# A change to a kernel

A Trainium2 kernel in raw Bass. Each change is traced through the code before it is run; then its result is given, and at the end why.

## The inputs

From the reference program:

~~~python
D_MODEL = 1024
BATCH = 1
SEQ = 512
DEPTH = 2
N_MIXERS = 2
N_A_LAYERS = (DEPTH + 1) // 2
N_B_LAYERS = DEPTH // 2
ATT_HEADS = 16
ATT_KV_HEADS = 4
HEAD_DIM = D_MODEL // ATT_HEADS
GROUP = ATT_HEADS // ATT_KV_HEADS
IDX_HEADS = 8
IDX_DIM = 64
TOPK_MAX = 256
Q_BLOCK = 128
ROPE_THETA = 10000.0
Q_COLS = ATT_HEADS * HEAD_DIM
KV_COLS = ATT_KV_HEADS * HEAD_DIM
IQ_COLS = IDX_HEADS * IDX_DIM
IK_COLS = IDX_DIM
IW_COLS = IDX_HEADS
IN_COLS = Q_COLS + 2 * KV_COLS + IQ_COLS + IK_COLS + IW_COLS
RWKV_HEAD = 64
RWKV_HEADS = D_MODEL // RWKV_HEAD
DECAY_LORA = 64
ICL_LORA = 64
GATE_LORA = 160
LNX_EPS = 64e-5
D_FF = 4 * D_MODEL
NORM_EPS = 1e-6
DEPTH_2 = 1
MIX_WIDTH = D_MODEL
CONV_WIDTH = MIX_WIDTH // 2
CONV_GROUPS = 8
CONV_K = 3
MLSTM_HEADS = 4
MLSTM_V_DIM = (MIX_WIDTH - CONV_WIDTH) // MLSTM_HEADS
MLSTM_QK_DIM = MLSTM_V_DIM // 2
CHUNK = 128
D_FF_2 = 2816
FFN_RESIDUAL_SCALE = 0.5
EPS = 1e-6
NEG_INF = -1e30
W_IN_COLS = sum(IN_SIZES)
def setup_inputs(seed=0):
    out = dict(first_inputs(seed))
    for name, value in second_inputs(seed + 1).items():
        if name != "x":
            out[name + "_2"] = value
    return out
def setup_inputs(seed=0):
    import zlib
    import numpy as np
    out = dict(_drawn_inputs(seed))
    spreads = {}
    factors = {'rwkv_w1': 6.418,
     'rwkv_w2': 6.699,
     'rwkv_lnx_w': 4.32,
     'rwkv_lnx_b': 3.651,
     'conv_b_2': 4.972,
     'gate_i_bias_2': 8.0,
     'mlstm_norm_2': 3.249,
     'norm_ffn2_post_2': 3.633}
    for name, (base, spread) in spreads.items():
        noise = np.random.default_rng([zlib.crc32(name.encode()), seed]).standard_normal(out[name].shape)
        drawn = base * np.exp(spread * noise) if base else spread * noise
        out[name] = __import__('jax').numpy.asarray(drawn.astype(out[name].dtype))
    for name, factor in factors.items():
        out[name] = (out[name] * factor).astype(out[name].dtype)
    return out
~~~

## The kernel

This version passes the check below. Parts that the changes do not touch are left out, as marked.

~~~python
import numpy as np
from contextlib import ExitStack
from itertools import chain
import concourse.bass as bass
from concourse import mybir
from concourse.alu_op_type import AluOpType as ALU
F32 = mybir.dt.float32
F32R = mybir.dt.float32r
I32 = mybir.dt.int32
ACT = mybir.ActivationFunctionType
AX = mybir.AxisListType
P = 128
T = 512
D = 1024
KT = D // P
NB = T // P
HD = 64
# ... lines 18 to 22 left out
BASE = 1 << SEED
TOPK = min(256, T // 4)
D_FF, D_FF2 = 4 * D, 2816
Q_COLS, KV_COLS, IQ_COLS, IK_COLS, IW_COLS = 1024, 256, 512, 64, 8
# ... lines 27 to 89 left out
    def tick(self, *events):
        self.n += self.step
        for e in events:
            assert e not in self.value, e
            self.value[e] = self.n
        return self.sem, self.step
    def at(self, event):
        return self.sem, self.value[event] if event in self.value else self.told[event] if self.told else 1
    def now(self):
        return self.sem, self.n
# ... lines 100 to 102 left out
    def take(self, use, keep=False):
        self.turn = (self.turn + 1) % 8
        while self.turn in self.kept:
            self.turn = (self.turn + 1) % 8
        if keep:
            self.kept.add(self.turn)
        self.holder[use] = self.turn
        return self.turn
    def give(self, use):
        self.kept.discard(self.holder[use])
# ... lines 113 to 125 left out
        self.mix_loaded = new("mix_consts_loaded", 16)
# ... lines 127 to 135 left out
        self.h_hi = new("h_hi_written")
        self.squared = new("squared")
        self.root = new("root_taken")
# ... lines 139 to 145 left out
        self.h_lo = new("h_lo_written")
        self.ssq = new("ssq_added")
        self.rstd = new("rstd_ready")
        self.diag = new("rstd_diagonal")
        self.rb = new("rstd_row_kept")
        self.vector_step = new("vector_step")
# ... lines 152 to 169 left out
        self.bias = new("bias_ready")
# ... lines 171 to 173 left out
        self.recip = new("sums_inverted")
# ... lines 175 to 179 left out
        self.v_kept = new("v_kept")
# ... lines 181 to 184 left out
        self.f_out = new("ffn_out_kept")
        self.normed = new("post_normed")
        self.rw_h = new("rwkv_h")
        self.mixed = new("mixed_with_shift")
# ... lines 189 to 216 left out
        self.gate = new("gate_kept")
        self.mix_kept = new("mixer_kept")
        self.gate_act = new("gate_rows_activated")
        self.row_turned = new("rows_turned")
        self.row = new("rows_ready")
        self.sig = new("o_gated")
        self.mx_scored = new("mixer_scored")
        self.mx_score = new("mixer_scores_kept")
        self.picked = new("row_picked")
        self.mx_arg = new("exponent_argument")
        self.mx_exp = new("exponential")
        self.mx_masked = new("exponential_masked")
        self.weight = new("weighted")
        self.mx_sum = new("values_summed")
        self.num = new("numerator_kept")
        self.head = new("head_ready")
# ... lines 233 to 238 left out
        self.bank = Banks([self.ctx.enter_context(nc.psum_tensor(f"bank{i}", [P, T], F32)) for i in range(8)])
# ... lines 240 to 243 left out
        self.stat = self.sb("stat", [P, 6, NB])
# ... lines 245 to 249 left out
        self.scratch = [self.sb(f"scratch{i}", [P, T]) for i in range(6)]
        self.squares = self.scratch[0:4]
# ... lines 252 to 262 left out
    def sb(self, name, shape, dt=F32, ctx=None, **kw):
        return (ctx or self.ctx).enter_context(self.nc.sbuf_tensor(name, shape, dt, **kw))
    def constants(self, group, ctx=None, **kw):
        t = self.sb(f"const_{group}", [P, sum(_CONST[n].shape[1] for n in GROUPS[group])], F32, ctx, **kw)
        at = 0
# ... lines 268 to 272 left out
    def c(self, name, rows=P):
        return self.consts[name][0:rows, :]
    def vec(self, name, j):
        return self.vecs[:, VAT[name] + j:VAT[name] + j + 1]
# ... lines 277 to 280 left out
        self.Hh = self.sb(f"h_hi{n}", [P, KT, T], F32R, self.op_ctx)
        self.Hl = self.sb(f"h_lo{n}", [P, KT, T], F32R, self.op_ctx)
# ... lines 283 to 360 left out
        for n, (rows, at, nk, cols, width, src) in enumerate(parts):
# ... lines 362 to 374 left out
        name, _, cut = k.pieces[i]
# ... lines 376 to 395 left out
        name, _, cut = k.pieces[i]
# ... lines 397 to 418 left out
def take(k, use, signal, event, keep=False):
    b = k.bank.take(use, keep)
    if b in k.bank.free:
        freed_by, freed_at = k.bank.free[b]
        k.pe.wait_ge(*freed_by.at(freed_at))
    k.bank.frees(use, signal, event)
    return k.bank[use]
# ... lines 426 to 437 left out
def linear_tensor(k, stage, name, kt_all, groups, xh, xl, x_signal, x_event, freed_by, after_strip=None, after_piece=None):
    pe, s, strips, n_pieces = k.pe, k.s, 0, 0
    for cg in range(groups):
        outs = [take(k, (stage, 4 * cg + o), *freed_by(4 * cg + o), keep=True) for o in range(4)]
        for k0 in range(0, kt_all, 4):
            nk = min(4, kt_all - k0)
            i, wh, wl = take_weights(k, name)
            for o in range(4):
                for kt in range(k0, k0 + nk):
                    if o == 0 and cg == 0:
                        pe.wait_ge(*x_signal.at(x_event(kt)))
                    w = slice((kt - k0) * 512 + o * P, (kt - k0) * 512 + o * P + P)
                    mm = mm3(pe, outs[o][:, :], wh[:, w], wl[:, w], xh[:, kt, :], xl[:, kt, :], kt == 0, kt == kt_all - 1)
                events = [(stage, 4 * cg + o)] if k0 + nk == kt_all else []
                if o == 3:
                    events += [("piece", i), (stage, "x", cg, k0)]
                if events:
                    mm.then_inc(*s.linear.tick(*events))
                if k0 + nk == kt_all:
                    k.bank.give((stage, 4 * cg + o))
                if after_strip:
                    after_strip(strips)
                strips += 1
            if after_piece:
                after_piece(n_pieces)
            n_pieces += 1
# ... lines 464 to 507 left out
        scale = k.vec("final_norm", j) if g else 1.0
# ... lines 509 to 515 left out
def add_square(k, engine, adder, stage, j, gained=False):
# ... lines 517 to 549 left out
    k.dve.tensor_tensor(k.diag[:, :, :], k.c("ident").unsqueeze(1).to_broadcast([P, NB, P]),
                        k.stat[:, row, :].unsqueeze(2).to_broadcast([P, NB, P]),
                        ALU.mult).then_inc(*k.s.diag.tick(stage))
# ... lines 553 to 559 left out
    k.dve.tensor_copy(k.rb, k.bank[stage, "rstd"][:, :]).then_inc(*k.s.rb.tick(stage))
# ... lines 561 to 579 left out
    ident = k.c("ident")
# ... lines 581 to 635 left out
    sb = lambda n, sh, dt=F32: k.sb(n, sh, dt, ctx)
    k.rope_t = sb("rope", [P, 2 * T])
    k.Q, k.K, k.V = sb("q_t", [P, KT, T]), sb("k_t", [P, 2, T]), sb("v", [P, NB, KV_COLS])
# ... lines 639 to 683 left out
def index_step_tensor(k, step):
# ... lines 685 to 687 left out
    p0 = HD * (h % 2)
# ... lines 689 to 734 left out
UNITS = [(q, b) for q in range(KT) for b in range(NB)]
RECIP, TURNED, SUMMED = 1, 3, 4
def attention_tensor(k):
    pe, s, N = k.pe, k.s, len(UNITS)
    sums = [take(k, ("o", q), s.h_lo, ("wo", q), keep=True) for q in range(2)]
    for n in range(N + SUMMED):
        if n < N:
# ... lines 742 to 744 left out
            for u in range(2):
                out = take(k, ("logits", n, u), s.shifted, (n, u))
                rows = slice(HD * u, HD * u + HD)
# ... lines 748 to 776 left out
def attention_vector(k):
    dve, s, N = k.dve, k.s, len(UNITS)
# ... lines 779 to 807 left out
def attention_scalar(k):
    act, s, N = k.act, k.s, len(UNITS)
    for n in range(N + SUMMED):
        if n < N:
            w = WIDTH[UNITS[n][1]]
            for u in range(2):
# ... lines 814 to 817 left out
                act.activation(p, p, ACT.Exp, bias=k.small[:, n % 8, 0, u:u + 1], scale=-1.0,
                               accum_out=k.small[:, n % 8, 1, u:u + 1]).then_inc(*s.exp.tick((n, u)))
# ... lines 820 to 840 left out
def dsa_tensor(k):
# ... lines 842 to 844 left out
    for kt in range(KT):
        pe.wait_ge(*s.h_lo.at(("dsa", kt)))
        w = slice(kt * 136, kt * 136 + P)
        mm = mm3(pe, out[:, :], wh[:, w], wl[:, w], k.Hh[:, kt, :], k.Hl[:, kt, :], kt == 0, kt == KT - 1)
# ... lines 849 to 851 left out
    for kt in range(KT):
        w = slice(kt * 136 + IW_COLS, kt * 136 + IW_COLS + P)
        mm = mm3(pe, out[:, :], wh[:, w], wl[:, w], k.Hh[:, kt, :], k.Hl[:, kt, :], kt == 0, kt == KT - 1)
# ... lines 855 to 860 left out
        mm = pe.transpose(out[:, 32 * t:32 * t + 32], k.rel[0][quad, t * P:t * P + P], k.c("ident")[quad, quad])
# ... lines 862 to 873 left out
    for g in range(2):
        outs = [take(k, ("dsa", ("q", 4 * g + o)), s.rope_raw, ("q", 4 * g + o), keep=True) for o in range(4)]
# ... lines 876 to 896 left out
    for k0 in range(0, KT, 4):
# ... lines 898 to 904 left out
        for t in range(NB):
            for kt in range(k0, k0 + 4):
                w, ts = slice((kt - k0) * 512 + KV_COLS, (kt - k0) * 512 + 512), slice(t * P, t * P + P)
# ... lines 908 to 919 left out
def dsa_scalar(k):
# ... lines 921 to 945 left out
    for t in range(NB):
# ... lines 947 to 949 left out
        act.activation(k.V[:, t, :], k.bank["dsa", "v", t][:, 0:KV_COLS], ACT.Copy,
                       scale=k.stat[:, 0, t:t + 1]).then_inc(*s.v_kept.tick(("dsa", t)))
# ... lines 952 to 1008 left out
    name, at = GAIN[stage]
# ... lines 1010 to 1018 left out
def out_proj_vector(k, stage, then, o, before=None):
# ... lines 1020 to 1029 left out
def mlp_tensor(k, l):
    s, stage = k.s, f"mlp{l}"
    def rstd(n):
# ... lines 1033 to 1041 left out
def mlp_vector(k, l, then):
    dve, s, stage = k.dve, k.s, f"mlp{l}"
    def rstd(n):
# ... lines 1045 to 1065 left out
def mlp_scalar(k, l, then):
    act, s, stage = k.act, k.s, f"mlp{l}"
    def root(n):
        if n == 0:
            root_scalar(k, stage)
# ... lines 1071 to 1088 left out
    k.Y = k.sb(f"f_out{tag}", [P, KT, T], F32, ctx)
def gate_of(o):
    return o // 4 * 2 + o % 2, o % 4 // 2
def ffn_tensor(k, tag):
    s, stage = k.s, f"ffn{tag}"
    def rstd(n):
# ... lines 1095 to 1109 left out
        linear_tensor(k, ("f_out", tag, g), "ffn_out", nu, 2, k.Fh, k.Fl, s.u_lo, lambda kt: (tag, g, kt),
                      lambda o: (s.f_out, (tag, g, o)))
    post_norm_tensor(k, "post" + tag)
def ffn_vector(k, tag, x_event, then):
    dve, s, stage = k.dve, k.s, f"ffn{tag}"
    def rstd(n):
# ... lines 1116 to 1157 left out
def ffn_scalar(k, tag, then):
    act, s, stage = k.act, k.s, f"ffn{tag}"
    def root(n):
        if n == 0 and tag == "1":
            final_norm_scalar(k)
        elif n == 0:
            root_scalar(k, stage)
# ... lines 1165 to 1186 left out
def final_norm_vector(k, n):
    dve, s, st = k.dve, k.s, k.stat
    if n == 1:
        sums = k.bank["ffn1", "ssq"][:, 0:2 * NB].rearrange("p (r t) -> p r t", r=2)
# ... lines 1191 to 1197 left out
        dve.tensor_tensor(st[:, 3, :], st[:, 2, :], st[:, 0, :], ALU.mult).then_inc(*s.rstd.tick("both"))
# ... lines 1199 to 1222 left out
        dve.scalar_tensor_tensor(out=r[:, :], in0=k.Y[:, j, :], scalar=k.vec(name, j), in1=k.bank[stage, "rstd"][:, :],
                                 op0=ALU.mult, op1=ALU.mult).then_inc(*s.normed.tick((stage, j)))
# ... lines 1225 to 1250 left out
def mixed(k, mix):
# ... lines 1252 to 1254 left out
    k.R, k.K, k.V = sbr("rw_r", [P, KT, T]), sbr("rw_k", [P, KT, T]), sbr("rw_v", [P, NB, D])
# ... lines 1256 to 1273 left out
    for c, at in ((W_, 0), (A_, HD)):
# ... lines 1275 to 1323 left out
def rwkv_tensor(k):
# ... lines 1325 to 1328 left out
    for g in range(2):
        outs = [take(k, ("rwkv_v", g, t), s.v_kept, ("rwkv", g, t), keep=True) for t in range(NB)]
        for k0 in range(0, KT, 4):
            i, wh, wl = take_weights(k, "v")
            for kt in range(k0, k0 + 4):
# ... lines 1334 to 1336 left out
                for t in range(NB):
                    ts = slice(t * P, t * P + P)
# ... lines 1339 to 1391 left out
def rwkv_scalar(k, mlp_stage):
# ... lines 1393 to 1414 left out
    def keep(stage, name, dst):
        def evacuate(o):
            act.wait_ge(*s.linear.at((stage, o)))
            act.activation(dst[:, o, :], k.bank[stage, o][:, :], ACT.Copy).then_inc(*s.r_kept.tick((name, o)))
            if name == "k":
# ... lines 1420 to 1422 left out
                act.activation(k.scratch[o % 6][:, :], k.K[:, o, :], ACT.Square,
                               scale=k.vec("rwkv_k_k", o)).then_inc(*s.k_sq.tick(o))
# ... lines 1425 to 1447 left out
    for _ in range(4):
        cut_lo(k, min(k.turn("pool", "k") + 1, last))
def core_memory(k, ctx):
    sb = lambda n, sh: k.sb(n, sh, F32, ctx)
# ... lines 1452 to 1481 left out
    for _, n in sorted(((i + 0.5) / steps, n) for n, (_, steps) in enumerate(parts) for i in range(steps)):
        next(parts[n][0], None)
    for part, _ in parts:
        for _ in part:
# ... lines 1486 to 1500 left out
def core_tensor(k):
# ... lines 1502 to 1504 left out
    def head(j):
# ... lines 1506 to 1511 left out
        for _ in range(8):
# ... lines 1513 to 1532 left out
    def gram(j, n):
        left, right, _ = grams(k, j)[n]
        outs = [take(k, ("gram", j, u, n), s.masked, (j, u, n)) for u in range(2)]
        for t in range(NB):
            for u in range(2):
                hs, ts = slice(HD * u, HD * u + HD), slice(t * P, t * P + P)
# ... lines 1539 to 1558 left out
    def invert(j):
        LT, IX, XT = k.LT[j % 2], k.IX[j % 2], k.XT[j % 3]
        for lv in range(SEED, LEVELS + 1):
            for u in range(2):
# ... lines 1563 to 1566 left out
                if lv < LEVELS:
                    out = take(k, ("lx", j, lv, u), s.mx, (j, lv, u))
                    for t in range(NB):
                        ts = slice(t * P, t * P + P)
# ... lines 1571 to 1648 left out
        k.g2_piece, _, _ = take_weights(k, "g2")
# ... lines 1650 to 1652 left out
    mm = pe.matmul(out[:, :], g2[0:32, D + j * P:D + j * P + P], k.SG[0:32, 1, :], start=False, stop=True)
# ... lines 1654 to 1658 left out
def core_vector(k):
# ... lines 1660 to 1665 left out
        at = VAT[name]
# ... lines 1667 to 1672 left out
    def head(j):
        bt, end, mid = k.BT[j % 2], k.PE_[j % 4], k.PM[j % 4]
        K, R = k.K[:, j, :], k.R[:, j, :]
# ... lines 1676 to 1727 left out
        dve.tensor_tensor(k.KD[j % 2], K, DC, ALU.mult).then_inc(*s.prep.tick(("kt", j)))
# ... lines 1729 to 1796 left out
        for _ in range(2 * (KT - 1)):
# ... lines 1798 to 1801 left out
def core_scalar(k):
# ... lines 1803 to 1809 left out
    def head(j):
# ... lines 1811 to 1830 left out
        act.activation(DC, DC, ACT.Exp, scale=-1.0).then_inc(*s.exps.tick(("e2", j)))
        for _ in range(11):
# ... lines 1833 to 1842 left out
        for _ in range(7):
# ... lines 1844 to 1891 left out
def invert_blocks(k, j):
# ... lines 1893 to 1901 left out
    for r in range(1, BASE - 1):
        rows, right = slice(0, r), slice(r + 1, BASE)
# ... lines 1904 to 1911 left out
def core_sync(k):
    sp, s = k.sp, k.s
    N = 2 * NB
    def diagonal(name, b):
        rows = k.io[name][b * BASE:(b + 1) * BASE, :]
        return rows.rearrange("r (n c) -> n r c", n=N)[:, :, b * BASE:(b + 1) * BASE]
    def blocks(ap, b):
        return ap[b * N:(b + 1) * N, :].rearrange("n (r c) -> n r c", c=BASE)
# ... lines 1920 to 1951 left out
def rwkv_out_vector(k):
    dve, s = k.dve, k.s
    def lower(j):
        dve.wait_ge(*s.h_hi.at(("rwkv_wo", j)))
        dve.tensor_tensor(k.Hl[:, j, :], k.scratch[j % 6][:, :], k.Hh[:, j, :], ALU.subtract).then_inc(*s.h_lo.tick(("rwkv_wo", j)))
    for j in range(KT):
# ... lines 1958 to 1967 left out
        dve.tensor_tensor(by_chunk(o), by_chunk(o), k.V[:, :, j * P:(j + 1) * P], ALU.mult).then_inc(*s.mixed.tick(("gated", j)))
        if j:
            lower(j - 1)
    lower(KT - 1)
    dve.wait_ge(*s.x_back.at("x"))
    linear_vector(k, KT, 2, lambda o: out_proj_vector(k, "rwkv_wo", "mlp1", o))
def rwkv_out_scalar(k):
# ... lines 1975 to 1977 left out
    for j in range(KT):
        act.wait_ge(*s.mixed.at(("gated", j)))
        act.activation(k.Hh[:, j, :], k.scratch[j % 6][:, :], ACT.Copy).then_inc(*s.h_hi.tick(("rwkv_wo", j)))
    linear_scalar(k, "rwkv_wo", KT, 2, lambda o: out_proj_scalar(k, "rwkv_wo", "mlp1", o))
def rwkv_out_gpsimd(k):
    k.turn("pool", "g2")
    cut_lo(k, k.place["pool"] + 1)
# ... lines 1985 to 2010 stand in the diff
    pe, s = k.pe, k.s
    for _ in range(5):
        yield
    out = take(k, "mx_ct", s.row, "ct")
    pe.wait_ge(*s.row.at("stabiliser"))
# ... lines 2016 to 2021 stand in the diff
    act.wait_ge(*s.row.at("forget"))
    act.activation(k.e[:, :], k.lf[:, :], ACT.Abs).then_inc(*s.gate_act.tick("abs"))
    act.wait_ge(*s.gate_act.at("abs"))
    act.activation(k.e[:, :], k.e[:, :], ACT.Exp, scale=-1.0).then_inc(*s.gate_act.tick("exp_abs"))
    act.wait_ge(*s.row.at("one_more"))
    act.activation(k.l[:, :], k.u[:, :], ACT.Ln).then_inc(*s.gate_act.tick("ln"))
# ... lines 2028 to 2031 left out
    act.wait_ge(*s.row.at("stabiliser"))
    act.activation(k.en[:, :], k.dz[:, :], ACT.Exp, scale=-1.0).then_inc(*s.gate_act.tick("en"))
def gate_rows_vector(k):
    dve, s = k.dve, k.s
    e, u, l, dz, cn, lf, nm = (b[:, :] for b in (k.e, k.u, k.l, k.dz, k.cn, k.lf, k.nm))
    dve.wait_ge(*s.gate_act.at("gates"))
# ... lines 2038 to 2062 left out
    dve.scalar_tensor_tensor(out=lf, in0=lf, scalar=0.0, in1=l, op0=ALU.min, op1=ALU.subtract).then_inc(*s.row.tick())
    dve.wait_ge(*s.row.now())
    dve.tensor_tensor_scan(u, k.ones_r[:, :], lf, 0.0, ALU.mult, ALU.add).then_inc(*s.row.tick())
    yield
    dve.wait_ge(*s.row.now())
    dve.tensor_tensor(cn, cn, u, ALU.subtract).then_inc(*s.row.tick())
    dve.wait_ge(*s.row.now())
    dve.tensor_tensor_scan(l, cn, cn, -3.0e38, ALU.max, ALU.max).then_inc(*s.row.tick())
    dve.wait_ge(*s.row.now())
    dve.tensor_tensor(u, u, l, ALU.add).then_inc(*s.row.tick())
    yield
    dve.tensor_copy(k.e[:, :], cn).then_inc(*s.row.tick())
    dve.wait_ge(*s.row.now())
    dve.tensor_copy(k.e[BWD, :], k.cn[BWD, ::-1]).then_inc(*s.row.tick())
    dve.tensor_scalar(k.nm[FWD, :], k.l[FWD, :], -1.0, None, ALU.mult).then_inc(*s.row.tick())
    dve.tensor_scalar(k.nm[BWD, :], k.l[BWD, ::-1], -1.0, None, ALU.mult).then_inc(*s.row.tick())
# ... lines 2079 to 2085 stand in the diff
    i, wh, wl = take_weights(k, "gates")
    for kt in range(KT):
        pe.wait_ge(*s.h_lo.at(("mix", kt)))
        w = slice(kt * P, kt * P + P)
        mm = mm3(pe, out[:, :], wh[:, w], wl[:, w], k.Hh[:, kt, :], k.Hl[:, kt, :], kt == 0, kt == KT - 1)
    mm.then_inc(*s.linear.tick("gates", ("piece", i)))
    rstd_sum_tensor(k, "mix", s.ssq_pool)
    rstd_spread_tensor(k, "mix", s.rb, "mix")
    steps = gate_rows_tensor(k)
    step = lambda n: next(steps, None)
    from_h = lambda kt: ("mix", kt)
    linear_tensor(k, "mq", "mq", KT, 1, k.Hh, k.Hl, s.h_lo, from_h, lambda o: (s.mix_kept, ("mq", o)), None, step)
    outs = [take(k, ("mv", t), s.v_kept, ("mix", t), keep=True) for t in range(NB)]
    for k0 in range(0, KT, 4):
        i, wh, wl = take_weights(k, "mv")
        for kt in range(k0, k0 + 4):
            w = slice((kt - k0) * T, (kt - k0) * T + T)
            for t in range(NB):
                ts = slice(t * P, t * P + P)
                mm = mm3(pe, outs[t][:, :], k.Hh[:, kt, ts], k.Hl[:, kt, ts], wh[:, w], wl[:, w], kt == 0, kt == KT - 1)
        mm.then_inc(*s.linear.tick(("piece", i), *(["mv"] if k0 else [])))
        step(k0)
    for t in range(NB):
        k.bank.give(("mv", t))
# ... lines 2110 to 2170 stand in the diff
    act.dma_start(k.const_mix[:, :], k.io["const_mix"]).then_inc(*s.mix_loaded.tick("mix"))
    cut_hi(k, k.turn("act", "gates") + 1)
    root_scalar(k, "mix")
    act.wait_ge(*s.mix_kept.at("gates"))
    act.activation(k.GT[:, :], k.GT[:, :], ACT.Identity, bias=k.vec("gates", 0)).then_inc(*s.gate_act.tick("gates"))
    steps = gate_rows_scalar(k)
    step = lambda n: next(steps, None)
    linear_scalar(k, "mq", KT, 1, None, step)
    for k0 in range(0, KT, 4):
        cut_hi(k, k.turn("act", "mv") + 1)
        step(k0)
    for t in range(NB):
# ... lines 2183 to 2189 stand in the diff
    for name in ("cg", "hc", "bg", "mo"):
        linear_scalar(k, name, KT, 1, gate if name == "mo" else None, step)
    for o in range(4):
        act.wait_ge(*s.mix_kept.at(("bg", o)))
        act.wait_ge(*s.linear.at(x_used("mo", 1, o)))
        act.activation(k.Hh[:, o, :], k.U[:, o, 1:T + 1], ACT.Copy).then_inc(*s.h_hi.tick(("mixed", o)))
    mlstm_scalar(k)
# ... lines 2197 to 2237 stand in the diff
    dve.wait_ge(*s.rb.at("mix"))
    dve.tensor_tensor(k.GT[:, :], k.bank["gates"][:, :], k.rb, ALU.mult).then_inc(*s.mix_kept.tick("gates"))
    steps = gate_rows_vector(k)
    step = lambda n: next(steps, None)
    def q_out(o):
        dve.wait_ge(*s.linear.at(("mq", o)))
        dve.tensor_tensor(k.QK[:, o, :], k.bank["mq", o][:, :], k.rb, ALU.mult).then_inc(*s.mix_kept.tick(("mq", o)))
    def cg_out(o):
        dve.wait_ge(*s.linear.at(("cg", o)))
        dve.tensor_tensor(k.U[:, o, 1:T + 1], k.bank["cg", o][:, :], k.rb, ALU.mult).then_inc(*s.mix_kept.tick(("cg", o)))
    def hc_out(o):
        u = k.U[:, o, 1:T + 1]
        dve.wait_ge(*s.mix_kept.at(("cg", o)))
        dve.tensor_tensor(u, u, k.rb, ALU.mult).then_inc(*s.vector_step.tick())
        dve.wait_ge(*s.linear.at(("hc", o)))
# ... lines 2253 to 2259 stand in the diff
                          ALU.add).then_inc(*s.vector_step.tick())
        for tap in (1, 2):
            dve.wait_ge(*s.vector_step.now())
            dve.scalar_tensor_tensor(out=y, in0=k.U[:, o, tap:tap + T], scalar=k.vec("conv_w_2", 4 * tap + o), in1=y, op0=ALU.mult,
                                     op1=ALU.add).then_inc(*s.vector_step.tick())
        dve.wait_ge(*s.vector_step.now())
        dve.tensor_tensor(y, y, k.rb, ALU.mult).then_inc(*s.vector_step.tick())
        dve.wait_ge(*s.vector_step.now())
        dve.wait_ge(*s.linear.at(("bg", o)))
        dve.tensor_tensor(k.U[:, o, 1:T + 1], y, k.bank["bg", o][:, :], ALU.mult).then_inc(*s.mix_kept.tick(("bg", o)))
    def o_out(o):
        dve.wait_ge(*s.linear.at(("mo", o)))
        dve.tensor_tensor(k.OS[:, o, :], k.bank["mo", o][:, :], k.rb, ALU.mult).then_inc(*s.mix_kept.tick(("mo", o)))
    def y_out(o):
        if o == 0:
            dve.wait_ge(*s.h_lo.at(("mixed", KT - 1)))
        dve.wait_ge(*s.linear.at(("mix_out", o)))
        dve.tensor_copy(k.Y[:, o, :], k.bank["mix_out", o][:, :]).then_inc(*s.f_out.tick(("mix", o)))
# ... lines 2278 to 2282 left out
        linear_vector(k, KT, 1, out, None, step)
    for o in range(4):
        dve.wait_ge(*s.h_hi.at(("mixed", o)))
        dve.tensor_tensor(k.Hl[:, o, :], k.U[:, o, 1:T + 1], k.Hh[:, o, :], ALU.subtract).then_inc(*s.h_lo.tick(("mixed", o)))
    mlstm_vector(k)
# ... lines 2288 to 2338 stand in the diff
    linear_gpsimd(k, "mq", KT, 1)
    linear_gpsimd(k, "mv", KT, 1)
# ... lines 2341 to 2350 stand in the diff
    v0 = [p[0] for p in k.pieces].index("v")
    with k.ctx:
        with ExitStack() as ctx:
            k.xin, k.vecs_in = k.sb("x_in", [P, NB, D], F32, ctx), k.sb("vecs_in", [P, 2, P], F32, ctx)
            load_x_tensor(k)
# ... lines 2356 to 2423 left out
def host_arrays(inputs):
    rows = []
# ... lines 2426 to 2441 left out
def program(nc, arrays, told=None):
    io = {}
    for name, a in arrays.items():
        io[name] = nc.dram_tensor(f"in_{name}", a.shape, F32, kind="ExternalInput").ap()
    io["x_kept"] = nc.dram_tensor("x_kept", [P, KT, T], F32).ap()
    for name in ("triangles", "inverses", "inverses_t"):
        io[name] = nc.dram_tensor(name, [P, 2 * T], F32).ap()
    io["out"] = nc.dram_tensor("out", _OUT, F32, kind="ExternalOutput").ap()
# ... lines 2450 to 2461 left out
~~~

## The check

Each version is built for the chip and then run in the instruction-level simulator with its race detector on. The run must end, and the outputs must be finite and agree with the reference within bounds. A version can fail by a data race, a semaphore race, a deadlock, NaN or inf, wrong values, a read of memory that it has not written, or a refusal by the build. The simulator fills memory that was never written with NaN and refuses most reads of bytes that still belong to an earlier tile. The race detector takes semaphore waits and drains, with what follows from them, as order. Queue order serves between TensorE's matmuls and transposes, except in the row-tile case below; on another engine it does not order a compute instruction's write after an earlier compute instruction's read, whatever the distance. It also counts as data races, when nothing orders them, two engines on one PSUM bank and 32-partition quadrant, reads included; two matmuls from different row tiles of one tiling mode into one bank and quadrant; and two Pool instructions in which different Q7 cores both read or both write the same 16 partitions, the cores being counted from each operand's start partition. A wait on an engine's compute instruction covers its earlier compute instructions. Most reads of SBUF or PSUM bytes last written under another tensor's name are refused, padding included.

## Change 1, to the kernel above

~~~diff
--- before.py
+++ after.py
@@ -1985,26 +1985,39 @@
     linear_gpsimd(k, "rwkv_wo", KT, 2)
 NH, DK = 4, 64
 FWD, BWD = slice(0, 32), slice(32, 64)
-MX_ITEMS = [(h, d, n, si) for h in range(NH) for d in range(2)
-            for n, si in enumerate(range(NB) if d == 0 else range(NB - 1, -1, -1))]
-MX_AHEAD = 3
+MX_GROUPS = [(h, d) for h in range(NH) for d in range(2)]
+NG = len(MX_GROUPS)
+VW = P + 2
 def mixer_memory(k, ctx):
     sb = lambda n, sh: k.sb(n, sh, F32, ctx)
     k.const_mix = k.constants("mix", ctx)
-    k.QK, k.V, k.OS = sb("mx_qk", [P, 4, T]), sb("mx_v", [P, NB, T]), sb("mx_o", [P, 4, T])
+    k.QK, k.V, k.OS = sb("mx_qk", [P, 4, T]), sb("mx_v", [P, NB, NH, VW]), sb("mx_o", [P, 4, T])
     k.U = sb("mx_u", [P, 4, T + 2])
-    k.S_, k.NS = sb("mx_s", [P, NB, T]), sb("mx_num", [P, 2, NH, T])
+    k.S_, k.Y = sb("mx_s", [P, NB, T]), sb("mx_y", [P, KT, T])
     k.GT = sb("mx_gates", [P, T])
     k.ones_r, k.lf, k.e, k.u, k.l, k.dz, k.cn, k.nm, k.en = (
         sb(f"mx_row_{n}", [HD, T]) for n in ("one", "lf", "e", "u", "l", "dz", "c", "nm", "en"))
-    k.CT = sb("mx_ct", [P, NB, HD])
+    k.CT, k.NCT, k.EN = (sb(f"mx_{n}", [P, NB, HD]) for n in ("ct", "less_ct", "ent"))
+    k.R, k.SS = sb("mx_recip", [P, NG, NB]), sb("mx_squares", [P, NH, NB])
     k.mx_scores = [[k.S_[:, si, :] for si in range(NB)], [k.U[:, si, 1:T + 1] for si in range(NB)]]
-    k.Y = k.NS[:, :, :, :].rearrange("p d h t -> p (d h) t")
-def item_tokens(item):
-    _, d, _, si = item
-    return slice(si * P, T) if d == 0 else slice(0, si * P + P)
-def mx_scratch(k, n):
-    return k.scratch[n % 6][:, :]
+def mx_tiles(k, g):
+    return [k.scratch[3 * (g % 3) + i][:, :] if g % 3 < 2 else k.Y[:, NH + i, :] for i in range(3)]
+def head_out(k, h):
+    return k.Y[:, h, :]
+def off_diagonal(d):
+    for n, si in enumerate(range(NB - 1) if d == 0 else range(NB - 1, 0, -1)):
+        ts = slice(si * P + P, T) if d == 0 else slice(0, si * P)
+        yield si, ts, (1, 2, 1)[n], (0, 0, 3 * P)[n]
+def weight_block(k, g, si, tb):
+    tiles = mx_tiles(k, g)
+    if si == tb:
+        return tiles[0][:, si * P:si * P + P]
+    for s, ts, tile, at in off_diagonal(MX_GROUPS[g][1]):
+        if s == si:
+            return tiles[tile][:, at + tb * P - ts.start:at + tb * P - ts.start + P]
+def gate_column(g):
+    h, d = MX_GROUPS[g]
+    return slice(32 * d + h, 32 * d + h + 1)
 def row_of(d):
     return slice(32 * d, 32 * d + 4)
 def gate_rows_tensor(k):
@@ -2016,6 +2029,11 @@
     for t in range(NB):
         mm = pe.transpose(out[:, HD * t:HD * t + HD], k.e[:, t * P:t * P + P], k.c("ident", HD)[:, 0:HD])
     mm.then_inc(*s.row_turned.tick("ct"))
+    out = take(k, "mx_en", s.row, "en")
+    pe.wait_ge(*s.gate_act.at("en"))
+    for t in range(NB):
+        mm = pe.transpose(out[:, HD * t:HD * t + HD], k.en[:, t * P:t * P + P], k.c("ident", HD)[:, 0:HD])
+    mm.then_inc(*s.row_turned.tick("en"))
 def gate_rows_scalar(k):
     act, s = k.act, k.s
     yield
@@ -2079,7 +2097,11 @@
     dve.tensor_copy(k.dz[FWD, :], k.u[FWD, :]).then_inc(*s.row.tick())
     dve.tensor_copy(k.dz[BWD, :], k.u[BWD, ::-1]).then_inc(*s.row.tick("stabiliser"))
     dve.wait_ge(*s.row_turned.at("ct"))
+    dve.tensor_scalar(k.NCT[:, :, :], k.bank["mx_ct"][:, 0:NB * HD].rearrange("p (c r) -> p c r", c=NB), -1.0, None,
+                      ALU.mult).then_inc(*s.row.tick())
     dve.tensor_copy(k.CT[:, :, :], k.bank["mx_ct"][:, 0:NB * HD]).then_inc(*s.row.tick("ct"))
+    dve.wait_ge(*s.row_turned.at("en"))
+    dve.tensor_copy(k.EN[:, :, :], k.bank["mx_en"][:, 0:NB * HD]).then_inc(*s.row.tick("en"))
 def mixer_tensor(k):
     pe, s, c = k.pe, k.s, k.c
     out = take(k, "gates", s.mix_kept, "gates")
@@ -2110,61 +2132,61 @@
     for name in ("cg", "hc", "bg", "mo"):
         linear_tensor(k, name, name, KT, 1, k.Hh, k.Hl, s.h_lo, from_h, lambda o: (s.mix_kept, (name, o)), None, step)
     mlstm_tensor(k)
-    linear_tensor(k, "mix_out", "mix_out", KT, 2, k.Hh, k.Hl, s.h_lo, lambda kt: ("mixed", kt), lambda o: (s.f_out, ("mix", o)))
+    def turn_heads(n):
+        if n in (2, 3):
+            head_turned_tensor(k, n)
+    linear_tensor(k, "mix_out", "mix_out", KT, 2, k.Hh, k.Hl, s.h_lo, lambda kt: ("mixed", kt), lambda o: (s.f_out, ("mix", o)),
+                  turn_heads)
     post_norm_tensor(k, "mixpost")
 def mlstm_tensor(k):
-    pe, s, c, N = k.pe, k.s, k.c, len(MX_ITEMS)
-    den = take(k, "den", s.gate_act, "den", keep=True)
-    for m in range(N + MX_AHEAD):
-        if m < N:
-            h, d, n, si = MX_ITEMS[m]
-            if n == 0:
-                if d == 0:
-                    p0 = DK * (h % 2)
-                    for b in range(NB):
-                        out = take(k, ("mx_score", h, b), s.mx_score, (h, b))
-                        pe.wait_ge(*s.mix_kept.at(("mq", h // 2)))
-                        pe.wait_ge(*s.mix_kept.at(("mq", 2 + h // 2)))
-                        pe.matmul(out[:, :], k.QK[p0:p0 + DK, 2 + h // 2, b * P:(b + 1) * P], k.QK[p0:p0 + DK, h // 2, :],
-                                  start=True, stop=True).then_inc(*s.mx_scored.tick((h, b)))
-                out = take(k, ("mx_row", h, d), s.mx_arg, m + NB - 1, keep=True)
-                take(k, ("mx_sum", h, d), s.num, (d, h), keep=True)
-                pe.wait_ge(*s.mix_loaded.at("mix"))
-                pe.wait_ge(*s.row.at("stabiliser"))
-                pe.matmul(out[:, :], c("row_pick")[row_of(d), h * P:h * P + P], k.nm[row_of(d), :], start=True,
-                          stop=True).then_inc(*s.picked.tick(("nm", h, d)))
-            if n == NB - 1:
-                k.bank.give(("mx_row", h, d))
-        if m >= MX_AHEAD:
-            h, d, n, si = MX_ITEMS[m - MX_AHEAD]
-            ts, w = item_tokens(MX_ITEMS[m - MX_AHEAD]), mx_scratch(k, 4 + m - MX_AHEAD)
-            if m == MX_AHEAD:
-                pe.wait_ge(*s.v_kept.at(("mix", NB - 1)))
-            pe.wait_ge(*s.weight.at(m - MX_AHEAD))
-            pe.matmul(k.bank["mx_sum", h, d][:, ts], k.V[:, si, h * P:h * P + P], w[:, ts], start=(n == 0), stop=(n == NB - 1))
-            pe.matmul(den[32 * d:32 * d + 32, ts], c("one_col")[:, 32 - h:64 - h], w[:, ts], start=(n == 0 and h == 0),
-                      stop=(n == NB - 1 and h == NH - 1)).then_inc(*s.mx_sum.tick(m - MX_AHEAD))
-            if n == NB - 1:
-                k.bank.give(("mx_sum", h, d))
-    k.bank.give("den")
-    ss = take(k, "head_squares", s.gate_act, "head_root", keep=True)
-    for h in range(NH + 1):
-        if h < NH:
-            for d in range(2):
-                out = take(k, ("mx_den", d, h), s.head, ("scaled", d, h))
-                pe.wait_ge(*s.row.at("den"))
-                pe.matmul(out[:, :], c("row_pick")[row_of(d), h * P:h * P + P], k.e[row_of(d), :], start=True,
-                          stop=True).then_inc(*s.picked.tick(("den", d, h)))
-        if h:
-            pe.wait_ge(*s.squared.at(("head", h - 1)))
-            pe.matmul(ss[0:32, :], c("one_col")[:, 33 - h:65 - h], mx_scratch(k, 4 + N + h - 1), start=(h == 1),
-                      stop=(h == NH)).then_inc(*s.mx_sum.tick(("squares", h - 1)))
-    k.bank.give("head_squares")
-    for h in range(NH):
-        out = take(k, ("mx_rstd", h), s.head, ("normed", h))
-        pe.wait_ge(*s.row.at("head_rstd"))
-        pe.matmul(out[:, :], c("row_pick")[0:4, h * P:h * P + P], k.u[0:4, :], start=True,
-                  stop=True).then_inc(*s.picked.tick(("rstd", h)))
+    pe, s, c = k.pe, k.s, k.c
+    def scores(h, b):
+        p0 = DK * (h % 2)
+        out = take(k, ("mx_score", h, b), s.mx_score, (h, b))
+        pe.wait_ge(*s.mix_kept.at(("mq", h // 2)))
+        pe.wait_ge(*s.mix_kept.at(("mq", 2 + h // 2)))
+        pe.matmul(out[:, :], k.QK[p0:p0 + DK, 2 + h // 2, b * P:(b + 1) * P], k.QK[p0:p0 + DK, h // 2, :],
+                  start=True, stop=True).then_inc(*s.mx_scored.tick((h, b)))
+    def pick(g):
+        h, d = MX_GROUPS[g]
+        out = take(k, ("mx_row", g), s.mx_exp, ("rows", g))
+        pe.matmul(out[:, :], c("row_pick")[row_of(d), h * P:h * P + P], k.nm[row_of(d), :], start=True,
+                  stop=True).then_inc(*s.picked.tick(g))
+    def sums(g):
+        h, d = MX_GROUPS[g]
+        outs = [take(k, ("mx_sum", g, i), *((s.head, ("added", g, 2 * i + 1)) if d else (s.num, (g, 2 * i + 1)))) for i in range(2)]
+        pe.wait_ge(*s.weight.at(g))
+        for tb in range(NB):
+            seen = range(tb + 1) if d == 0 else range(tb, NB)
+            for si in seen:
+                mm = pe.matmul(outs[tb // 2][:, tb % 2 * VW:tb % 2 * VW + VW], weight_block(k, g, si, tb), k.V[:, si, h, :],
+                               start=(si == seen[0]), stop=(si == seen[-1]))
+        mm.then_inc(*s.mx_sum.tick(g))
+    for b in range(NB):
+        scores(0, b)
+    pe.wait_ge(*s.mix_loaded.at("mix"))
+    pe.wait_ge(*s.row.at("stabiliser"))
+    pick(0)
+    pick(1)
+    pe.wait_ge(*s.v_kept.at(("mix", NB - 1)))
+    pe.wait_ge(*s.row.at("v_ones"))
+    for g in range(NG):
+        h, d = MX_GROUPS[g]
+        if h + 1 < NH:
+            for b in (2 * d, 2 * d + 1):
+                scores(h + 1, b)
+        if g + 2 < NG:
+            pick(g + 2)
+        sums(g)
+    for h in range(2):
+        head_turned_tensor(k, h)
+def head_turned_tensor(k, h):
+    pe, s = k.pe, k.s
+    out = take(k, ("mx_head", h), s.head, ("gated", h))
+    pe.wait_ge(*s.head.at(("normed", h)))
+    for tb in range(NB):
+        mm = pe.transpose(out[:, tb * P:tb * P + P], head_out(k, h)[:, tb * P:tb * P + P], k.c("ident"))
+    mm.then_inc(*s.picked.tick(("head", h)))
 def mixer_scalar(k):
     act, s = k.act, k.s
     act.wait_ge(*s.x.at(("post1", KT - 1)))
@@ -2183,7 +2205,7 @@
         act.wait_ge(*s.linear.at("mv"))
         if t == 0:
             act.wait_ge(*s.rstd.at("mix"))
-        act.activation(k.V[:, t, :], k.bank["mv", t][:, :], ACT.Copy, scale=k.stat[:, 0, t:t + 1]).then_inc(*s.v_kept.tick(("mix", t)))
+        act.activation(k.V[:, t, :, 0:P], k.bank["mv", t][:, :].rearrange("p (h v) -> p h v", h=NH), ACT.Copy, scale=k.stat[:, 0, t:t + 1]).then_inc(*s.v_kept.tick(("mix", t)))
     def gate(o):
         act.wait_ge(*s.mix_kept.at(("mo", o)))
         act.activation(k.OS[:, o, :], k.OS[:, o, :], ACT.Sigmoid).then_inc(*s.sig.tick(o))
@@ -2197,41 +2219,78 @@
     linear_scalar(k, "mix_out", KT, 2, lambda o: square_scalar(k, "mixpost", o, k.Y[:, o, :], (s.f_out, ("mix", o)), s.ssq))
     post_norm_scalar(k, "mixpost", "ffn2")
 def mlstm_scalar(k):
-    act, s, N = k.act, k.s, len(MX_ITEMS)
-    for m in range(N + MX_AHEAD):
-        if m < N:
-            h, d, n, si = MX_ITEMS[m]
-            if n == 0 and d == 0:
-                for b in range(NB):
-                    act.wait_ge(*s.mx_scored.at((h, b)))
-                    if h >= 2:
-                        act.wait_ge(*s.weight.at(8 * (h - 2) + 7))
-                    elif h == 1:
-                        act.wait_ge(*s.h_lo.at(("mixed", 3)))
-                    act.activation(k.mx_scores[h % 2][b], k.bank["mx_score", h, b][:, :], ACT.Copy,
-                                   scale=DK ** -0.5).then_inc(*s.mx_score.tick((h, b)))
-            w = mx_scratch(k, 4 + m)[:, item_tokens(MX_ITEMS[m])]
-            act.wait_ge(*s.mx_arg.at(m))
-            act.activation(w, w, ACT.Exp).then_inc(*s.mx_exp.tick(m))
-        if m >= MX_AHEAD:
-            h, d, n, si = MX_ITEMS[m - MX_AHEAD]
-            if n == NB - 1:
-                act.wait_ge(*s.mx_sum.at(m - MX_AHEAD))
-                act.activation(k.NS[:, d, h, :], k.bank["mx_sum", h, d][:, :], ACT.Copy).then_inc(*s.num.tick((d, h)))
-    act.activation(k.e[:, :], k.bank["den"][0:HD, :], ACT.Abs).then_inc(*s.gate_act.tick("den"))
-    for h in range(NH):
-        act.wait_ge(*s.head.at(("sum", h)))
-        act.activation(mx_scratch(k, 4 + N + h), k.NS[:, 0, h, :], ACT.Square).then_inc(*s.squared.tick(("head", h)))
-    act.wait_ge(*s.mx_sum.at(("squares", NH - 1)))
-    act.activation(k.u[0:32, :], k.bank["head_squares"][0:32, :], ACT.Sqrt, bias=k.c("eps")[0:32, 0:1],
-                   scale=1.0 / P).then_inc(*s.gate_act.tick("head_root"))
+    act, s = k.act, k.s
+    def scores(h, b):
+        act.wait_ge(*s.mx_scored.at((h, b)))
+        if h >= 2:
+            act.wait_ge(*s.weight.at(2 * (h - 2) + 1))
+        elif h == 1:
+            act.wait_ge(*s.h_lo.at(("mixed", 3)))
+        act.activation(k.mx_scores[h % 2][b], k.bank["mx_score", h, b][:, :], ACT.Copy,
+                       scale=DK ** -0.5).then_inc(*s.mx_score.tick((h, b)))
+    def exponents(g):
+        h, d = MX_GROUPS[g]
+        tiles, row = mx_tiles(k, g), k.bank["mx_row", g]
+        bias = lambda si: k.CT[:, si, gate_column(g)]
+        act.wait_ge(*s.picked.at(g))
+        act.wait_ge(*s.row.at("ct"))
+        if g >= 3:
+            act.wait_ge(*s.mx_sum.at(g - 3))
+        for si, ts, tile, at in off_diagonal(d):
+            act.activation(tiles[tile][:, at:at + ts.stop - ts.start], row[:, ts], ACT.Exp, bias=bias(si)).then_inc(
+                *s.mx_exp.tick(("off", g, si)))
+        act.wait_ge(*s.mx_arg.at(g))
+        for si in range(NB):
+            block = tiles[0][:, si * P:si * P + P]
+            act.activation(block, block, ACT.Exp, bias=bias(si)).then_inc(
+                *s.mx_exp.tick(*([("diagonal", g), ("rows", g)] if si == NB - 1 else [])))
+    def denominator(g):
+        act.wait_ge(*s.mx_sum.at(g))
+        for i in range(2):
+            act.activation(k.R[:, g, 2 * i:2 * i + 2], k.bank["mx_sum", g, i][:, P:P + VW + 1:VW], ACT.Abs).then_inc(
+                *s.gate_act.tick(*([("den", g)] if i else [])))
+    def numerator(g):
+        h, d = MX_GROUPS[g]
+        if d == 0:
+            act.wait_ge(*s.row.at(("recip", g)))
+        else:
+            act.wait_ge(*s.head.at(("added", g, NB - 1)))
+        for tb in range(NB):
+            block = head_out(k, h)[:, tb * P:tb * P + P]
+            if d == 0:
+                act.activation(block, k.bank["mx_sum", g, tb // 2][:, tb % 2 * VW:tb % 2 * VW + P], ACT.Copy,
+                               scale=k.R[:, g, tb:tb + 1]).then_inc(*s.num.tick((g, tb)))
+            else:
+                act.activation(k.Y[:, KT - 1, tb * P:tb * P + P], block, ACT.Square,
+                               accum_out=k.SS[:, h, tb:tb + 1]).then_inc(*s.squared.tick(*([("head", h)] if tb == NB - 1 else [])))
+    def root(h):
+        act.wait_ge(*s.squared.at(("head", h + 1)))
+        act.activation(k.SS[:, h:h + 2, :], k.SS[:, h:h + 2, :], ACT.Sqrt, bias=k.c("eps")[:, 0:1],
+                       scale=1.0 / P).then_inc(*s.gate_act.tick(("head_root", h)))
+    for b in range(NB):
+        scores(0, b)
+    for g in range(NG + 3):
+        if g < NG:
+            h, d = MX_GROUPS[g]
+            if h + 1 < NH:
+                for b in (2 * d, 2 * d + 1):
+                    scores(h + 1, b)
+            exponents(g)
+        if 2 <= g < NG + 2:
+            denominator(g - 2)
+        if g >= 3:
+            numerator(g - 3)
+        if g == 6:
+            root(0)
+    root(2)
     for h in range(NH):
         act.wait_ge(*s.head.at(("gated", h)))
-        act.activation(k.Hh[:, 4 + h, :], mx_scratch(k, 8 + N + h), ACT.Copy).then_inc(*s.h_hi.tick(("mixed", 4 + h)))
+        act.activation(k.Hh[:, 4 + h, :], k.OS[:, h, :], ACT.Copy).then_inc(*s.h_hi.tick(("mixed", 4 + h)))
 def mixer_vector(k):
     dve, s = k.dve, k.s
     dve.memset(k.U[:, :, 0:T + 2:T + 1], 0.0).then_inc(*s.row.tick("pad"))
     dve.memset(k.ones_r[:, :], 1.0).then_inc(*s.row.tick("ones"))
+    dve.memset(k.V[:, :, :, P:VW], 1.0).then_inc(*s.row.tick("v_ones"))
     rstd_vector(k, "mix")
     keep_rstd_vector(k, "mix")
     dve.wait_ge(*s.linear.at("gates"))
@@ -2253,7 +2312,7 @@
         dve.wait_ge(*s.vector_step.now())
         dve.tensor_tensor(u, u, k.bank["hc", o][:, :], ALU.mult).then_inc(*s.mix_kept.tick(("hc", o)))
     def bg_out(o):
-        y = mx_scratch(k, o)
+        y = k.scratch[o][:, :]
         dve.wait_ge(*s.mix_kept.at(("hc", o)))
         dve.wait_ge(*s.row.at("pad"))
         dve.tensor_scalar(y, k.U[:, o, 0:T], k.vec("conv_w_2", o), k.vec("conv_b_2", o), ALU.mult,
@@ -2288,51 +2347,78 @@
     linear_vector(k, KT, 2, y_out)
     post_norm_vector(k, "mixpost", "norm_mix_post_2", 1.0, lambda j: ("post1", j), "ffn2")
 def mlstm_vector(k):
-    dve, s, N = k.dve, k.s, len(MX_ITEMS)
-    for m in range(N + MX_AHEAD):
-        if m < N:
-            h, d, n, si = MX_ITEMS[m]
-            ts = item_tokens(MX_ITEMS[m])
-            if m >= 6:
-                dve.wait_ge(*s.mx_sum.at(m - 6))
-            if m == 0:
-                dve.wait_ge(*s.row.at("ct"))
-            if n == 0:
-                dve.wait_ge(*s.picked.at(("nm", h, d)))
-            dve.tensor_scalar(mx_scratch(k, 4 + m)[:, ts], k.bank["mx_row", h, d][:, ts], k.CT[:, si, 32 * d + h:32 * d + h + 1], 0.0,
-                              ALU.add, ALU.min).then_inc(*s.mx_arg.tick(m))
-        if m >= MX_AHEAD:
-            h, d, n, si = MX_ITEMS[m - MX_AHEAD]
-            ts = item_tokens(MX_ITEMS[m - MX_AHEAD])
-            w = mx_scratch(k, 4 + m - MX_AHEAD)[:, ts]
-            dve.wait_ge(*s.mx_masked.at(m - MX_AHEAD))
+    dve, s = k.dve, k.s
+    blocks = lambda ap: ap.rearrange("p (c t) -> p c t", c=NB)
+    def arguments(g):
+        dve.wait_ge(*s.picked.at(g))
+        dve.wait_ge(*s.row.at("ct"))
+        if g >= 3:
+            dve.wait_ge(*s.mx_sum.at(g - 3))
+        dve.tensor_tensor(blocks(mx_tiles(k, g)[0]), blocks(k.bank["mx_row", g][:, :]),
+                          k.NCT[:, :, gate_column(g)].to_broadcast([P, NB, P]), ALU.min).then_inc(*s.mx_arg.tick(g))
+    def weights(g):
+        h, d = MX_GROUPS[g]
+        tiles, scores = mx_tiles(k, g), k.mx_scores[h % 2]
+        for si, ts, tile, at in off_diagonal(d):
+            w = tiles[tile][:, at:at + ts.stop - ts.start]
             dve.wait_ge(*s.mx_score.at((h, si)))
-            dve.tensor_tensor(w, w, k.mx_scores[h % 2][si][:, ts], ALU.mult).then_inc(*s.weight.tick(m - MX_AHEAD))
-    dve.wait_ge(*s.gate_act.at("den"))
-    dve.tensor_tensor(k.e[:, :], k.e[:, :], k.en[:, :], ALU.max).then_inc(*s.row.tick("den_max"))
-    dve.wait_ge(*s.row.at("den_max"))
-    dve.reciprocal(k.e[:, :], k.e[:, :]).then_inc(*s.row.tick("den"))
-    for h in range(NH):
-        for d in range(2):
-            dve.wait_ge(*s.picked.at(("den", d, h)))
-            dve.wait_ge(*s.num.at((d, h)))
-            dve.tensor_tensor(k.NS[:, d, h, :], k.NS[:, d, h, :], k.bank["mx_den", d, h][:, :],
-                              ALU.mult).then_inc(*s.head.tick(("scaled", d, h)))
-        dve.wait_ge(*s.head.at(("scaled", 1, h)))
-        dve.tensor_tensor(k.NS[:, 0, h, :], k.NS[:, 0, h, :], k.NS[:, 1, h, :], ALU.add).then_inc(*s.head.tick(("sum", h)))
-    dve.wait_ge(*s.gate_act.at("head_root"))
-    dve.reciprocal(k.u[0:32, :], k.u[0:32, :]).then_inc(*s.row.tick("head_rstd"))
-    for h in range(NH):
-        o = mx_scratch(k, 8 + N + h)
-        dve.wait_ge(*s.picked.at(("rstd", h)))
-        dve.wait_ge(*s.head.at(("sum", h)))
-        dve.scalar_tensor_tensor(out=o, in0=k.NS[:, 0, h, :], scalar=k.vec("mlstm_norm_2", h), in1=k.bank["mx_rstd", h][:, :],
-                                 op0=ALU.mult, op1=ALU.mult).then_inc(*s.head.tick(("normed", h)))
-        dve.wait_ge(*s.head.at(("normed", h)))
+            dve.wait_ge(*s.mx_exp.at(("off", g, si)))
+            dve.tensor_tensor(w, w, scores[si][:, ts], ALU.mult).then_inc(*s.vector_step.tick())
+        dve.wait_ge(*s.mx_score.at((h, NB - 1)))
+        dve.wait_ge(*s.mx_masked.at(g))
+        for si in range(NB):
+            w = tiles[0][:, si * P:si * P + P]
+            dve.tensor_tensor(w, w, scores[si][:, si * P:si * P + P], ALU.mult).then_inc(*s.weight.tick(*([g] if si == NB - 1 else [])))
+    def divide(g):
+        h, d = MX_GROUPS[g]
+        r = k.R[:, g, :]
+        dve.wait_ge(*s.gate_act.at(("den", g)))
+        dve.wait_ge(*s.row.at("en"))
+        dve.tensor_tensor(r, r, k.EN[:, :, 32 * d + h], ALU.max).then_inc(*s.row.tick())
+        dve.wait_ge(*s.row.now())
+        dve.reciprocal(r, r).then_inc(*s.row.tick(("recip", g)))
+        if d:
+            dve.wait_ge(*s.row.now())
+            for tb in range(NB):
+                block = head_out(k, h)[:, tb * P:tb * P + P]
+                dve.wait_ge(*s.num.at((g - 1, tb)))
+                dve.scalar_tensor_tensor(out=block, in0=k.bank["mx_sum", g, tb // 2][:, tb % 2 * VW:tb % 2 * VW + P],
+                                         scalar=k.R[:, g, tb:tb + 1], in1=block, op0=ALU.mult, op1=ALU.add).then_inc(
+                    *s.head.tick(("added", g, tb)))
+    def normalise(h0):
+        dve.wait_ge(*s.gate_act.at(("head_root", h0)))
+        dve.reciprocal(k.SS[:, h0:h0 + 2, :], k.SS[:, h0:h0 + 2, :]).then_inc(*s.row.tick())
+        dve.wait_ge(*s.row.now())
+        for h in (h0, h0 + 1):
+            o = blocks(head_out(k, h))
+            dve.tensor_tensor(o, o, k.SS[:, h, :].unsqueeze(2).to_broadcast([P, NB, P]), ALU.mult).then_inc(*s.head.tick(("normed", h)))
+    def gate(h):
+        o = k.OS[:, h, :]
+        dve.wait_ge(*s.picked.at(("head", h)))
         dve.wait_ge(*s.sig.at(h))
-        dve.tensor_tensor(o, o, k.OS[:, h, :], ALU.mult).then_inc(*s.head.tick(("gated", h)))
+        dve.scalar_tensor_tensor(out=o, in0=k.bank["mx_head", h][:, :], scalar=k.vec("mlstm_norm_2", h), in1=o,
+                                 op0=ALU.mult, op1=ALU.mult).then_inc(*s.head.tick(("gated", h)))
+    def lower(h):
         dve.wait_ge(*s.h_hi.at(("mixed", 4 + h)))
-        dve.tensor_tensor(k.Hl[:, 4 + h, :], o, k.Hh[:, 4 + h, :], ALU.subtract).then_inc(*s.h_lo.tick(("mixed", 4 + h)))
+        dve.tensor_tensor(k.Hl[:, 4 + h, :], k.OS[:, h, :], k.Hh[:, 4 + h, :], ALU.subtract).then_inc(*s.h_lo.tick(("mixed", 4 + h)))
+    for g in range(NG + 2):
+        if g < NG:
+            arguments(g)
+        if 1 <= g <= NG:
+            weights(g - 1)
+        if g >= 2:
+            divide(g - 2)
+        if g == 7:
+            normalise(0)
+    gate(0)
+    gate(1)
+    normalise(2)
+    lower(0)
+    lower(1)
+    gate(2)
+    gate(3)
+    lower(2)
+    lower(3)
 def mixer_gpsimd(k):
     pool, s = k.pool, k.s
     cut_lo(k, k.turn("pool", "gates") + 1)
@@ -2341,10 +2427,11 @@
     for name in ("cg", "hc", "bg", "mo"):
         linear_gpsimd(k, name, KT, 1)
     pool.wait_ge(*s.mix_loaded.at("mix"))
-    for m, (h, d, n, si) in enumerate(MX_ITEMS):
-        block = mx_scratch(k, 4 + m)[:, si * P:si * P + P]
-        pool.wait_ge(*s.mx_exp.at(m))
-        pool.tensor_tensor(block, block, k.c("s_ge_t" if d else "s_le_t"), ALU.mult).then_inc(*s.mx_masked.tick(m))
+    for g, (h, d) in enumerate(MX_GROUPS):
+        tile = mx_tiles(k, g)[0].rearrange("p (c t) -> p c t", c=NB)
+        pool.wait_ge(*s.mx_exp.at(("diagonal", g)))
+        pool.tensor_tensor(tile, tile, k.c("s_ge_t" if d else "s_le_t").unsqueeze(1).to_broadcast([P, NB, P]),
+                           ALU.mult).then_inc(*s.mx_masked.tick(g))
     linear_gpsimd(k, "mix_out", KT, 2)
     post_norm_gpsimd(k, "ffn2")
 def build(k):
~~~

### Trace

1. The diff, in order.
- `mixer_memory`: `V` becomes [P, NB, NH, 130], `NS` becomes `Y`, and `NCT`, `EN`, `R`, `SS` are new. The items become eight groups (h, d), with three weight tiles each from `scratch` or `Y[:, 4..6]`.
- Gate rows: a second PSUM bank, `mx_en`, holds `en` transposed. DVE writes `NCT`, `CT` and `EN`.
- `mixer_tensor`/`mlstm_tensor`: scores, row picks, sums with tokens on the partitions, and head transposes.
- `mixer_scalar`/`mlstm_scalar`: `V` is written as a strided view. Off-diagonal exponentials read the picked row straight from PSUM. Denominators, numerators, squares and roots follow.
- `mixer_vector`/`mlstm_vector`: memset of the `V` ones, diagonal arguments, weights, division, normalising, gating.
- Pool: one mask instruction per group over four diagonal blocks.

2. Index arithmetic. For d=0, `off_diagonal` yields si=0 with [128,512) in tile 1 at 0, si=1 with [256,512) in tile 2 at 0, and si=2 with [384,512) in tile 1 at 384. For d=1 it yields si=3 with [0,384), si=2 with [0,256) and si=1 with [0,128), placed the same way. `weight_block` for si=1, tb=3, d=0 reads tile 2 at 384-256=128, inside the written 256 columns. `P:P + VW + 1:VW` names columns 128 and 258, the ones-column sums of both token blocks. The geometry is consistent.

3. Does dropping the clamp at 0 off the diagonal change values? There the source is always in the causal past, and `nm` is minus the running maximum of `cn`, so row + ct is at most 0. On the diagonal, min(row, -ct) + ct equals min(row + ct, 0). Values agree.

4. Are the new operands written first? `V[..., P:VW]` comes from the memset, and PE has `pe.wait_ge(*s.row.at("v_ones"))`. `V[..., 0:P]` comes from ACT, awaited at `v_kept ("mix", 3)`. `EN` is awaited at `row "en"`, and `NCT` is covered by `row "ct"`, a later tick of the same engine. What precedes the memset on the reused bytes is left out, so that ordering cannot be settled here.

5. Two accumulation groups share each sum bank. For tb=0 all matmuls finish their group before tb=1 begins with start=True. The Trainium skill's PSUM page says such a start clears bits and not data, so tb=0's finished sum survives.

6. Reuse of `scratch` at g=0: are the reads of `bg_out` finished? With eight banks in turn, scores(0,0..3) take the banks of `bg` and wait `mix_kept ("bg", o)`. `pick(0)` follows on PE, and both ACT and DVE wait `picked.at(0)`. That closes the handover of scratch 0 to 2.

7. Who reads bank `("mx_row", g)`? Two engines do. On ACT, `exponents(g)` waits `s.picked.at(g)`, then `s.row.at("ct")`, then for g>=3 `s.mx_sum.at(g - 3)`. It then runs `act.activation(tiles[tile][...], row[:, ts], ACT.Exp, ...)` with `row = k.bank["mx_row", g]`. On DVE, `arguments(g)` waits the same three and runs `dve.tensor_tensor(..., blocks(k.bank["mx_row", g][:, :]), ..., ALU.min)`. Both cover all 128 partitions, so all four quadrants of one bank.

8. Is there an order between those two reads? ACT waits `s.mx_arg.at(g)` only after its off-diagonal loop, so ACT's reads do not follow DVE's. DVE waits `mx_exp ("off", g, si)` only in `weights(g)`, one iteration after `arguments(g)`, so DVE's read does not follow ACT's.
 - For g=0, ACT passes scores(0,0..3) and then scores(1,0..1), which wait `h_lo ("mixed", 3)`. DVE ticks that before `mlstm_vector`, so it says nothing about `arguments(0)`.
 - For g=1 the wait of scores(1,2..3) on `h_lo ("mixed", 3)` adds nothing.
 - For g=7 ACT adds `mx_sum(4)`, which implies DVE's `weights(4)`, reached long before `arguments(7)`.
 
 No wait separates them in any group. The Trainium skill's PSUM page gives ScalarE read with VectorE read on one bank and quadrant as a collision, and the check counts it as a data race.

9. Do the sum banks have the same trouble? `denominator(g)` on ACT precedes `divide(g)` through `gate_act ("den", g)`. For even g only ACT reads the numerator. For odd g DVE reads after the denominator, and ACT's square reads `Y`. These banks are ordered.

10. Bank rotation in `mlstm_tensor`. The takes, counted from scores(0,0)=0, are: four scores 0-3, picks 4 and 5; at g=0 scores(1,0..1) 6 and 7, pick(2) 8, sums 9 and 10; at g=1 scores(1,2..3) 11 and 12, pick(3) 13, sums 14 and 15; at g=2 scores(2,0) is 16. With eight banks, 16 falls on pick(2)'s bank. PE must then wait `mx_exp ("rows", 2)` before scores(2,0). On ACT, iteration g=2 calls `scores(2, 0)`, waiting `mx_scored (2, 0)`, before `exponents(2)`. Each waits on the other: a cycle too, two groups after the unordered reads of group 0.

11. The remaining places, briefly. The Pool mask works on whole tiles of 128 partitions from partition 0, so each core keeps its own partitions. `head_turned_tensor` for heads 2 and 3 is issued between strips of `mix_out`, in the second block of output pieces' first strips at n=2 and n=3; heads 0 and 1 are turned earlier. DVE reaches `normalise(2)` after `gate(1)`, which needs only heads 0 and 1. The SBUF growth is about 2.3 KiB, and the total cannot be formed from the printed lines.

12. Two faults stand. The reads of bank `("mx_row", 0)` by ACT and DVE are unordered on every schedule and are met in the first group. The wait cycle at scores(2,0) is also certain but lies later, in the third group. With a detector that works from waits, the PSUM bank conflict should be reported first, with the hang as the alternative outcome.

Verdict before the run: it fails with a data race (chance of passing: 3 in 100).

### Result

The version failed with a data race.

~~~text
PsumBankConflict: PSUM bank conflict (core 0): Activation READ(bank7) and the earlier DVE READ(bank7) both use PSUM bank 7, partitions 0-31, and nothing orders them: the earlier instruction is DVE instruction #1350 and engine Activation is only synchronized with DVE instructions through #1349.
Prior Instruction I-17942 : DVE TensorTensor wait:S[rows_ready]>=28 out=[dt.float32@scratch0_set:[[512, 128], [1, 512]]] in=[dt.float32@bank7_set:[[512, 128], [1, 512]], dt.float32@mx_less_ct_set:[[256, 128], [64, 4], [0, 128]]] op=AluOpType.min  update:S[exponent_argument]++1
Current Instruction I-18381 : ACT Activation wait:S[rows_ready]>=28 out=[dt.float32@scratch1_set:[[512, 128], [1, 384]]] in=[dt.float32@bank7_set+128:[[512, 128], [1, 384]], dt.float32@mx_ct_set:[[256, 128], [1, 1]], 1, 0] func=ActivationFunctionType.Exp  update:S[exponential]++1
~~~

## Trying a fix

Step 8 found it. The message's bank 7 is `("mx_row", 0)`: DVE's `min` is #1350, while Activation's `Exp` is synchronized only through #1349. ACT must wait `mx_arg` first. Step 10's cycle also needs curing, as does the wait of `scores(2, 1)` on `num`.

~~~diff
--- before.py
+++ after.py
@@ -2237,8 +2237,8 @@
         if g >= 3:
             act.wait_ge(*s.mx_sum.at(g - 3))
+        act.wait_ge(*s.mx_arg.at(g))
         for si, ts, tile, at in off_diagonal(d):
             act.activation(tiles[tile][:, at:at + ts.stop - ts.start], row[:, ts], ACT.Exp, bias=bias(si)).then_inc(
                 *s.mx_exp.tick(("off", g, si)))
-        act.wait_ge(*s.mx_arg.at(g))
         for si in range(NB):
             block = tiles[0][:, si * P:si * P + P]
@@ -2270,5 +2270,10 @@
     for b in range(NB):
         scores(0, b)
-    for g in range(NG + 3):
+    for g in range(NG + 2):
+        if g < NG:
+            exponents(g)
+        if g >= 2:
+            denominator(g - 2)
+            numerator(g - 2)
         if g < NG:
             h, d = MX_GROUPS[g]
@@ -2276,9 +2281,4 @@
                 for b in (2 * d, 2 * d + 1):
                     scores(h + 1, b)
-            exponents(g)
-        if 2 <= g < NG + 2:
-            denominator(g - 2)
-        if g >= 3:
-            numerator(g - 3)
         if g == 6:
             root(0)
~~~

DVE's row read now precedes ACT's, and `("rows", g)` frees the bank after both. At a reuse distance of eight, `scores(2, 0)` needs `exponents(2)` and `scores(2, 1)` needs `numerator(0)`; both now come earlier on ACT. Recounting takes through heads 0 to 3 finds no cycle, since `numerator(g)` needs only DVE's `divide(g)` of the same iteration. The space total is unchanged. The risk is in values or races after group 0, which no run has reached. Chance of passing: 82 in 100.

The patched version passed the check.

The pass confirms that no unordered row read or wait cycle remains in the simulator; the patched version was not run on a chip. It cures the fault. "ACT must wait `mx_arg` first" is too strong: DVE waiting for ACT's reads would order them as well. The reordering of `numerator` and `scores` was not tested alone.

## Why change 1 failed

The deciding rule is in the check and the message: two engines on one PSUM bank and quadrant, reads included, need order. The kernel before change 1 read this row only on DVE; ACT worked on the SBUF result.

A chip would be harmed whenever the reads overlap: the Trainium skill's PSUM page measured ScalarE-read with VectorE-read collisions raising `PSUM_COLLISION` and mostly returning wrong data. No chip run was made here.

The trace in hindsight. The forecast before the run was right. Step 8 decided it, with step 7's list of waits. Its "No wait separates them in any group" is too wide, though it holds for group 0: before `exponents(2)` ACT's `scores(2, 0)` waits `s.weight.at(1)`, which DVE ticks in `weights(1)` after `arguments(2)`, and `scores(3, 0)` with `s.weight.at(3)` orders group 4 in the same way.

Step 11 is false in "in the second block of output pieces' first strips at n=2 and n=3": `turn_heads` is passed as `after_strip`, so n=2 and n=3 are o=2 and o=3 of the first piece, cg=0, k0=0.

Step 10's cycle recounts correctly: take 16 meets take 8, `pick(2)`. It is not the only one: take 17, `scores(2, 1)`, meets take 9, the first bank of `sums(0)`, which ACT freed only in iteration 3, in `numerator(0)`. The patched version runs `exponents(2)` and `numerator(0)` ahead of both scores. The hang itself was not run.

Step 4 left the bytes before the memset open; the patched version keeps that memset, so the simulator raises no objection there.

To carry over. When a change makes a second engine read or write a PSUM bank in a 32-partition quadrant that another engine also reads or writes, find the wait, direct or through a third engine, that orders the two accesses, and check that it stands before the first access of the engine that is to come second.
